# A change to a kernel

A Trainium2 kernel in Tile for eight cores. Each change is traced through the code before it is run; then its result is given, and at the end why.

## The inputs

From the reference program:

~~~python
D_MODEL = 1024
BATCH = 1
SEQ = 1024
DEPTH = 1
HEAD_DIM = 64
BLOCK = 128
RMS_EPS = 1e-6
SUBLN_EPS = 1e-5
A_HEADS = 4
A_QK = A_HEADS * 2 * HEAD_DIM
A_WIDTH = A_HEADS * 2 * HEAD_DIM
B_HEADS = 8
B_KV_HEADS = 2
B_GROUP = B_HEADS // B_KV_HEADS
B_WIDTH = B_HEADS * HEAD_DIM
B_KV = B_KV_HEADS * HEAD_DIM
WINDOW = 128
C_HEADS = 8
C_WIDTH = C_HEADS * HEAD_DIM
N_BRANCH = 3
SPLITS = (A_QK, A_QK, A_WIDTH, A_WIDTH,
          B_WIDTH, B_KV, B_KV, B_WIDTH,
          C_WIDTH, C_WIDTH, C_WIDTH, C_HEADS, C_WIDTH,
          N_BRANCH * D_MODEL)
D_IN = sum(SPLITS)
kernel_name = "hybrid_diff_swa_fox_gated_block"
_drawn_inputs = setup_float32
def setup_float32(seed: int = 0) -> dict:
    key = jax.random.key(0)
    ks = jax.random.split(key, 16)
    f32 = jnp.float32
    nrm = lambda k, shape: jax.random.normal(k, shape, dtype=f32)
    return {
        "x": nrm(ks[0], (BATCH, SEQ, D_MODEL)),
        "norm_gain": 1.0 + 0.05 * nrm(ks[1], (DEPTH, D_MODEL)),
        "w_in": nrm(ks[2], (DEPTH, D_MODEL, D_IN)) * D_MODEL ** -0.5,
        "b_forget": 0.1 * nrm(ks[3], (DEPTH, C_HEADS)),
        "lambda_q1": 0.1 * nrm(ks[4], (DEPTH, HEAD_DIM)),
        "lambda_k1": 0.1 * nrm(ks[5], (DEPTH, HEAD_DIM)),
        "lambda_q2": 0.1 * nrm(ks[6], (DEPTH, HEAD_DIM)),
        "lambda_k2": 0.1 * nrm(ks[7], (DEPTH, HEAD_DIM)),
        "subln_gain": 1.0 + 0.05 * nrm(ks[8], (DEPTH, 2 * HEAD_DIM)),
        "sinks": 0.5 * nrm(ks[9], (DEPTH, B_HEADS)),
        "w_up_a": nrm(ks[10], (DEPTH, A_WIDTH, D_MODEL)) * A_WIDTH ** -0.5,
        "w_up_b": nrm(ks[11], (DEPTH, B_WIDTH, D_MODEL)) * B_WIDTH ** -0.5,
        "w_up_c": nrm(ks[12], (DEPTH, C_WIDTH, D_MODEL)) * C_WIDTH ** -0.5,
        "w_o": nrm(ks[13], (DEPTH, D_MODEL, D_MODEL)) * D_MODEL ** -0.5,
        "final_gain": 1.0 + 0.05 * nrm(ks[14], (D_MODEL,)),
    }
def setup_float32(seed=0):
    import zlib
    import numpy as np
    out = dict(_drawn_inputs(seed))
    spreads = {}
    factors = {'b_forget': 5.764,
     'lambda_k1': 7.219,
     'lambda_q2': 7.594,
     'lambda_k2': 2.919,
     'subln_gain': 4.479,
     'sinks': 8.0}
    for name, (base, spread) in spreads.items():
        noise = np.random.default_rng([zlib.crc32(name.encode()), seed]).standard_normal(out[name].shape)
        drawn = base * np.exp(spread * noise) if base else spread * noise
        out[name] = __import__('jax').numpy.asarray(drawn.astype(out[name].dtype))
    for name, factor in factors.items():
        out[name] = (out[name] * factor).astype(out[name].dtype)
    return out
def setup_inputs():
    return {k: jnp.asarray(v).astype(jnp.bfloat16) for k, v in setup_float32(0).items()}
~~~

## The kernel

This version passes the check below.

~~~python
import numpy as np
import ml_dtypes
import concourse.bass as bass
import concourse.tile as tile
from concourse import libnrt, mybir
BF = mybir.dt.bfloat16
F32 = mybir.dt.float32
ALU = mybir.AluOpType
ACT = mybir.ActivationFunctionType
AX = mybir.AxisListType
GROUPS = [list(range(8))]
NEG = -1.0e30
O_QA, O_KA, O_VA, O_GA = 0, 512, 1024, 1536
O_QB, O_KB, O_VB, O_GB = 2048, 2560, 2688, 2816
O_QC, O_KC, O_VC, O_FC, O_GC, O_GM = 3328, 3840, 4352, 4864, 4872, 5384
def input_shard_spec():
    return {"x": (None, ("core_a", "core_b", "hbm"), None)}
def _tables():
    p = np.arange(128)[:, None]
    f = np.arange(128)[None, :]
    rel = np.broadcast_to(np.arange(1024)[None, :] - 896.0, (128, 1024))
    triu = (p <= f)
    cols = np.concatenate([np.arange(8)[None, :] * 128.0 + p, np.broadcast_to(np.arange(8)[None, :] * 128.0, (128, 8))], axis=1)
    big = np.concatenate([rel, triu, cols], axis=1).astype(np.float32)
    masks = np.concatenate([np.where(f > p, NEG, 0.0), np.where(p > f, NEG, 0.0), triu], axis=1)
    j = np.arange(256)[None, :]
    dist = p - j + 128
    tb = np.where((dist >= 0) & (dist < 128), -dist, NEG)
    tb0 = tb.copy()
    tb0[:, :128] = NEG
    tabb = np.stack([tb0] + [tb] * 7)
    slope = np.array([[2.0 ** (-2.0 * (r // 2 + 1))] for r in range(8)], np.float32)
    bf = ml_dtypes.bfloat16
    return big, masks.astype(bf), tabb.astype(bf), slope, np.eye(128).astype(bf)
def kernel(tc, ins, outs):
    nc = tc.nc
    big_np, masks_np, tabb_np, slope_np, ident_np = _tables()
    big_d = nc.inline_tensor(big_np, name="c_big")
    masks_d = nc.inline_tensor(masks_np, name="c_masks")
    tabb_d = nc.inline_tensor(tabb_np, name="c_tabb")
    slope_d = nc.inline_tensor(slope_np, name="c_slope")
    ident_d = nc.inline_tensor(ident_np, name="c_ident")
    out = outs[0]
    w_in = ins["w_in"][0].rearrange("(c p) n -> p c n", p=128)
    pid_s = nc.sync.partition_id()
    with (
        tc.sbuf_pool(name="const", bufs=1) as cp,
        tc.sbuf_pool(name="work", bufs=2) as wp,
        tc.psum_pool(name="ps", bufs=1) as pp,
        nc.allow_non_contiguous_dma(reason="column slices"),
        nc.allow_low_precision(reason="bf16 operands"),
    ):
        V, S, G, T = nc.vector, nc.scalar, nc.gpsimd, nc.tensor
        def ct(shape, dt, name, tag=None):
            return cp.tile(shape, dt, name=name, tag=tag or name)
        def after(ins, *others, sync=True):
            cls = mybir.DependencyClass.Sync if sync else mybir.DependencyClass.NoSync
            for o in others:
                tc.add_manual_dep(ins.ins, o.ins.name, mybir.DependencyInfo(cls, mybir.DependencyReason.DATA))
            return ins
        def chain(prev, ins):
            if prev is not None:
                after(ins, prev, sync=False)
            return ins
        x_sb = ct([128, 1024], BF, "x_sb")
        nc.sync.dma_start(out=x_sb[:], in_=ins["x"][0])
        gain = ct([128, 1024], BF, "gain")
        nc.sync.dma_start(out=gain[:], in_=ins["norm_gain"][0].partition_broadcast(128))
        ident = ct([128, 128], BF, "ident")
        nc.gpsimd.dma_start(out=ident[:], in_=ident_d[:, :])
        wv = ct([128, 8, 193], BF, "wv")
        nc.sync.dma_start(out=wv[:, :, 0:128], in_=w_in[:, :, bass.ds((pid_s // 2) * 128 + O_VA, 128)])
        nc.sync.dma_start(out=wv[:, :, 128:192], in_=w_in[:, :, bass.ds(pid_s * 64 + O_VC, 64)])
        nc.sync.dma_start(out=wv[:, :, 192:193], in_=w_in[:, :, bass.ds(pid_s + O_FC, 1)])
        bfor = ct([128, 1], BF, "bfor")
        nc.sync.dma_start(out=bfor[:], in_=ins["b_forget"][0:1, bass.ds(pid_s, 1)].partition_broadcast(128))
        ones = ct([128, 128], F32, "ones")
        G.memset(ones[:], 1.0)
        onesb = ct([128, 128], BF, "onesb")
        G.memset(onesb[:], 1.0)
        hl = ct([128, 8, 2, 64], BF, "hl")
        G.memset(hl[:], 0.0)
        vs = ct([128, 8, 194], BF, "vs")
        G.memset(vs[:, :, 128:129], 1.0)
        G.memset(vs[:, :, 193:194], 1.0)
        mhalf = ct([128, 4], F32, "mhalf")
        G.memset(mhalf[:], -0.5)
        junk = wp.tile([128, 1024], BF, name="junk", tag="junk", bufs=1)
        ss = ct([128, 1], F32, "ss")
        S.activation(junk[:], x_sb[:], ACT.Square, accum_out=ss[:])
        xg = wp.tile([128, 1024], BF, name="xg", tag="jk2")
        V.tensor_tensor(xg[:], x_sb[:], gain[:], ALU.mult)
        ms = ct([128, 1], F32, "ms")
        V.tensor_scalar(ms[:], ss[:], 1.0 / 1024, 1e-6, ALU.mult, ALU.add)
        rstd = ct([128, 1], F32, "rstd")
        G.tensor_tensor(rstd[:], ms[:], mhalf[:, 0:1], ALU.pow)
        xn = wp.tile([128, 1024], BF, name="xn", tag="jk2")
        V.tensor_scalar(xn[:], xg[:], rstd[:], None, ALU.mult)
        ht = ct([128, 8, 128], BF, "ht")
        htf = ht[:].rearrange("p c s -> p (c s)")
        for k, nm in enumerate(("pst", "po")):
            pst = pp.tile([128, 512], BF, name=nm, tag=nm)
            for c in range(4):
                T.transpose(pst[:, c * 128:(c + 1) * 128], xn[:, (k * 4 + c) * 128:(k * 4 + c + 1) * 128], ident[:])
            (S.copy if k else V.tensor_copy)(htf[:, k * 512:k * 512 + 512], pst[:])
        hta_t = ct([128, 2, 8, 4, 128], BF, "hta")
        hta = [hta_t[:, k] for k in range(2)]
        hold = ct([128, 1], F32, "hold")
        with tc.collective(replica_groups=GROUPS, shared_outs=[hta[0][:], hta[1][:]], sems=2) as cc:
            incs = []
            for k in range(2):
                incs.append(cc.remote_dma_broadcast_einops(
                    hta[k][:].rearrange("p r c s -> p r (c s)"), htf[:, k * 512:(k + 1) * 512],
                    remote_sem=cc.sems[k], repeat="R p f -> S p R f"))
            held = tc.keep_in_program_order(G.memset(hold[:], 0.0))
            for k in range(2):
                cc.wait_inc(cc.sems[k], incs[k], acquire=[hta[k][:]])
        def load(dst, src):
            return after(nc.sync.dma_start(out=dst, in_=src), held)
        def hx(sb, c):
            return hta[c // 4][:, sb, c % 4, :]
        wqk = ct([128, 8, 256], BF, "wqk")
        for k, off in enumerate((O_KA, O_KC, O_QA, O_QC)):
            load(wqk[:, :, k * 64:(k + 1) * 64], w_in[:, :, bass.ds(pid_s * 64 + off, 64)])
        slope = ct([128, 1], F32, "slope")
        load(slope[:], slope_d[bass.ds(pid_s, 1), :].partition_broadcast(128))
        big = ct([128, 1168], F32, "big")
        load(big[:], big_d[:, :])
        rel, triu, cols = big[:, 0:1024], big[:, 1024:1152], big[:, 1152:1168]
        masks = ct([128, 384], BF, "masks")
        load(masks[:], masks_d[:, :])
        maskq, maskk, triub = masks[:, 0:128], masks[:, 128:256], masks[:, 256:384]
        tabb = ct([128, 256], BF, "tabb")
        load(tabb[:], tabb_d[bass.ds(pid_s, 1), :, :].rearrange("o p n -> (o p) n"))
        sink = ct([128, 8], BF, "sink")
        load(sink[:], ins["sinks"][0].partition_broadcast(128))
        htp = ct([128, 2, 512], BF, "htp")
        for k in range(2):
            nc.sync.dma_start(out=htp[:, k, :], in_=hta[k][:].rearrange("p r c s -> p r (c s)")[:, bass.ds((pid_s + 7) % 8, 1), :].rearrange("p o f -> p (o f)"))
        wkvb = ct([128, 8, 256], BF, "wkvb")
        load(wkvb[:], w_in[:, :, O_KB:O_KB + 256])
        wqb = ct([128, 8, 512], BF, "wqb")
        load(wqb[:], w_in[:, :, O_QB:O_QB + 512])
        wg = ct([128, 8, 576], BF, "wg")
        for k, off in enumerate((O_GA, O_GB, O_GC)):
            load(wg[:, :, 384 + k * 64:448 + k * 64], w_in[:, :, bass.ds(pid_s * 64 + off, 64)])
        for b in (2, 1, 0):
            load(wg[:, :, b * 128:(b + 1) * 128], w_in[:, :, bass.ds(pid_s * 128 + O_GM + b * 1024, 128)])
        wup = {}
        for nm in ("b", "c", "a"):
            wup[nm] = ct([128, 4, 1024], BF, "wup_" + nm)
            load(wup[nm][:], ins["w_up_" + nm][0].rearrange("(c p) n -> p c n", p=128))
        wo = ct([128, 8, 1024], BF, "wo")
        for half in range(2):
            load(wo[:, half * 4:half * 4 + 4, :], ins["w_o"][0].rearrange("(c p) n -> p c n", p=128)[:, half * 4:half * 4 + 4, :])
        lam4 = ct([128, 4, 64], BF, "lam4")
        for k, nm in enumerate(("lambda_q1", "lambda_k1", "lambda_q2", "lambda_k2")):
            load(lam4[:, k, :], ins[nm][0].partition_broadcast(128))
        subg = ct([128, 128], BF, "subg")
        load(subg[:], ins["subln_gain"][0].partition_broadcast(128))
        fgain = ct([128, 1024], BF, "fgain", tag="gain")
        load(fgain[:], ins["final_gain"][:].partition_broadcast(128))
        def mm_tile():
            return pp.tile([128, 512], F32, name="mm", tag="mm", bufs=2)
        fz = ct([128, 8], F32, "fz")
        def sc_tile(nm):
            return pp.tile([128, 512], F32, name=nm, tag=nm, bufs=2)
        psv = [sc_tile(nm)[:].rearrange("p (b n) -> p b n", b=2) for nm in ("sa", "sa", "sc", "sc")]
        for kh in range(2):
            for sb in range(8):
                for c in range(4):
                    T.matmul(psv[sb // 2][:, sb % 2, 0:193], lhsT=hta[kh][:, sb, c, :], rhs=wv[:, kh * 4 + c, :],
                             start=kh == 0 and c == 0 and sb % 2 == 0, stop=kh == 1 and c == 3 and sb % 2 == 1)
        for g in range(4):
            V.tensor_scalar(fz[:, g * 2:g * 2 + 2], psv[g][:, :, 192], bfor[:], None, ALU.add)
            S.copy(vs[:, g * 2:g * 2 + 2, 0:128], psv[g][:, :, 0:128])
            S.copy(vs[:, g * 2:g * 2 + 2, 129:193], psv[g][:, :, 128:192])
        nab = ct([128, 8], F32, "nab")
        V.scalar_tensor_tensor(nab[:], fz[:], -1.0, fz[:], ALU.mult, ALU.min)
        ea = ct([128, 8], F32, "ea")
        S.activation(ea[:], nab[:], ACT.Exp)
        la = ct([128, 8], F32, "la")
        S.activation(la[:], ea[:], ACT.Ln, bias=1.0)
        nlogf = ct([128, 8], F32, "nlogf")
        mz = ct([128, 8], F32, "mz")
        V.tensor_scalar(mz[:], fz[:], 0.0, None, ALU.min)
        V.tensor_tensor(nlogf[:], la[:], mz[:], ALU.subtract)
        lhi = ct([128, 8], BF, "lhi")
        V.tensor_copy(lhi[:], nlogf[:])
        llo = ct([128, 8], BF, "llo")
        V.tensor_tensor(llo[:], nlogf[:], lhi[:], ALU.subtract)
        incl = ct([128, 8], F32, "incl")
        V.tensor_tensor_scan(incl[:], ones[:, 0:8], nlogf[:], 0.0, ALU.mult, ALU.add)
        excl = ct([128, 8], F32, "excl")
        V.tensor_tensor(excl[:], incl[:], nlogf[:], ALU.subtract)
        pse = pp.tile([128, 16], F32, name="po", tag="po")
        T.matmul(pse[:, 0:8], lhsT=ones[:], rhs=excl[:], start=True, stop=True)
        T.matmul(pse[:, 8:16], lhsT=ones[:], rhs=excl[:], start=True, stop=False)
        T.matmul(pse[:, 8:16], lhsT=triu, rhs=nlogf[:], start=False, stop=True)
        offc = ct([128, 16], F32, "offc")
        V.tensor_copy(offc[:], pse[:])
        cneg = ct([128, 1024], F32, "cneg")
        for half in range(2):
            ps = sc_tile("sa")
            for b in range(4):
                blk = half * 4 + b
                for k, part in enumerate((lhi, llo)):
                    T.matmul(ps[:, b * 128:(b + 1) * 128], lhsT=part[:, blk:blk + 1].to_broadcast([128, 128]),
                             rhs=triub, start=k == 0, stop=k == 1)
            V.tensor_tensor(cneg[:, half * 512:half * 512 + 512].rearrange("p (b k) -> p b k", b=4),
                            ps[:].rearrange("p (b k) -> p b k", b=4),
                            offc[:, half * 4:half * 4 + 4].unsqueeze(2).to_broadcast([128, 4, 128]), ALU.add)
        qT = ct([128, 1024], BF, "qT")
        kT = ct([128, 1024], BF, "kT")
        kts = []
        def qk(half):
            for w, dst in ((0, kT), (128, qT)):
                ps = mm_tile()
                for c in range(8):
                    T.matmul(ps[:].rearrange("p (a b) -> p a b", a=4), lhsT=wqk[:, c, w:w + 128],
                             rhs=hta[c // 4][:, half * 4:half * 4 + 4, c % 4, :], start=c == 0, stop=c == 7)
                if w:
                    S.mul(dst[:, half * 512:half * 512 + 512], ps[:], 0.125)
                else:
                    kts.append(V.tensor_copy(dst[:, half * 512:half * 512 + 512], ps[:]))
        accm = ct([128, 2, 8], F32, "accm")
        mxl = []
        def maxima(i):
            n = (i + 1) * 128
            for lo in range(0, n, 512):
                hi = min(n, lo + 512)
                w, last = hi - lo, hi == n
                psa, psc = sc_tile("sa"), sc_tile("sc")
                prev = None
                for ps, r in ((psc, 64), (psa, 0)):
                    prev = chain(prev, T.matmul(ps[:, 0:w], lhsT=qT[r:r + 64, i * 128:(i + 1) * 128], rhs=kT[r:r + 64, lo:hi], start=True, stop=not last))
                if last:
                    for ps in (psa, psc):
                        prev = chain(prev, T.matmul(ps[:, w - 128:w], lhsT=ident[:], rhs=maskq, start=False, stop=True))
                for h, ps, bias in ((0, psa, biasa[:, 1024 - n + lo:1024 - n + hi]), (1, psc, cneg[:, lo:hi])):
                    jk = wp.tile([128, 512], BF, name="jk", tag="jk")
                    acc = accm[:, h, i:i + 1]
                    mxl.append(V.tensor_tensor_reduce(jk[:, 0:w], ps[:, 0:w], bias, -1.0, acc if lo else 3.0e38, ALU.add, ALU.min, acc))
        qk(0)
        scol = ct([128, 16], F32, "scol")
        after(V.tensor_scalar(scol[:], cols, slope[:], None, ALU.mult), kts[0], sync=False)
        biasa = rel
        G.tensor_scalar(rel, rel, slope[:], None, ALU.mult)
        for i in range(4):
            maxima(i)
        qk(1)
        nsink = ct([128, 8], F32, "nsink")
        G.tensor_scalar(nsink[:], sink[:], -1.0, None, ALU.mult)
        negb = ct([128, 8], F32, "negb")
        rsb = ct([128, 8], F32, "rsb")
        pb = ct([128, 8, 256], BF, "pb")
        biasb = ct([128, 8, 256], BF, "biasb")
        for h in range(8):
            G.tensor_scalar(biasb[:, h, :], tabb[:], 2.0 ** (-(h + 1)), None, ALU.mult)
        def scores_b(t2):
            pl = sc_tile("sa")
            ph = sc_tile("sc")
            for k in range(2):
                t = t2 * 2 + k
                T.matmul(pl[:, k * 256:(k + 1) * 256], lhsT=qbT[0:64, t, :], rhs=kbT[0:64, t2, :], start=True, stop=True)
                T.matmul(ph[:, k * 256:(k + 1) * 256], lhsT=qbT[64:128, t, :], rhs=kbT[64:128, t2, :], start=True, stop=True)
            for k in range(2):
                for base, src in ((0, pl), (1, ph)):
                    h = (t2 * 2 + k) * 2 + base
                    tb = wp.tile([128, 256], F32, name="tb", tag="tb", bufs=2)
                    V.tensor_tensor_reduce(tb[:], src[:, k * 256:(k + 1) * 256], biasb[:, h, :], -1.0, nsink[:, h:h + 1],
                                           ALU.add, ALU.min, negb[:, h:h + 1])
                    S.activation(pb[:, h, :], tb[:], ACT.Exp, bias=negb[:, h:h + 1], scale=-1.0, accum_out=rsb[:, h:h + 1])
        maxima(4)
        maxima(5)
        qbT = ct([128, 4, 128], BF, "qbT")
        ps = mm_tile()
        for t in range(4):
            for c in range(8):
                T.matmul(ps[:, t * 128:(t + 1) * 128], lhsT=wqb[:, c, t * 128:(t + 1) * 128], rhs=ht[:, c, :], start=c == 0, stop=c == 7)
        S.mul(qbT[:].rearrange("p t s -> p (t s)"), ps[:], 0.125)
        kbT = ct([128, 2, 256], BF, "kbT")
        vb = ct([128, 2, 128], BF, "vb")
        ps = mm_tile()
        for blk, src in ((0, htp[:].rearrange("p k (c s) -> p (k c) s", c=4)), (1, ht[:])):
            for c in range(8):
                T.matmul(ps[:, blk * 128:(blk + 1) * 128], lhsT=wkvb[:, c, 0:128], rhs=src[:, c, :], start=c == 0, stop=c == 7)
            for c in range(8):
                T.matmul(ps[:, 256 + blk * 128:256 + (blk + 1) * 128], lhsT=src[:, c, :], rhs=wkvb[:, c, 128:256], start=c == 0, stop=c == 7)
        for kv in range(2):
            for dup in range(2):
                S.copy(kbT[dup * 64:dup * 64 + 64, kv, :], ps[kv * 64:kv * 64 + 64, 0:256])
        S.copy(vb[:].rearrange("p b k -> p (b k)"), ps[:, 256:512])
        scores_b(0)
        maxima(6)
        scores_b(1)
        maxima(7)
        esk = ct([128, 8], F32, "esk")
        V.tensor_tensor(esk[:], sink[:], negb[:], ALU.add)
        S.activation(esk[:], esk[:], ACT.Exp)
        rb = ct([128, 8], F32, "rb")
        V.tensor_tensor(rb[:], rsb[:], esk[:], ALU.add)
        V.reciprocal(rb[:], rb[:])
        yb_ps = pp.tile([128, 512], F32, name="yb_ps", tag="po")
        for hh in range(2):
            pst = pp.tile([128, 1024], BF, name="pst", tag="pst")
            for k in range(8):
                h, blk = hh * 4 + k // 2, k % 2
                T.transpose(pst[:, k * 128:(k + 1) * 128], pb[:, h, blk * 128:(blk + 1) * 128], ident[:])
            ptb = wp.tile([128, 1024], BF, name="ptb", tag="ptb")
            S.copy(ptb[:], pst[:])
            for k in range(8):
                h, blk = hh * 4 + k // 2, k % 2
                T.matmul(yb_ps[:, h * 64:(h + 1) * 64], lhsT=ptb[:, k * 128:(k + 1) * 128],
                         rhs=vb[:, blk, hh * 64:(hh + 1) * 64], start=blk == 0, stop=blk == 1)
        ybn = ct([128, 8, 64], BF, "ybn")
        V.tensor_tensor(ybn[:], yb_ps[:].rearrange("p (h d) -> p h d", h=8),
                        rb[:].unsqueeze(2).to_broadcast([128, 8, 64]), ALU.mult)
        nm = ct([128, 2, 8], F32, "nm")
        V.tensor_tensor(nm[:, 0, :], accm[:, 0, :], scol[:, 8:16], ALU.subtract)
        V.tensor_copy(nm[:, 1, :], accm[:, 1, :])
        nmv = nm[:].rearrange("p h i -> p i h")
        V.tensor_copy(hl[:, :, :, 0], nmv)
        V.tensor_tensor(hl[:, :, :, 1], nmv, hl[:, :, :, 0], ALU.subtract)
        mrow = ct([128, 1024], BF, "mrow")
        for half in range(2):
            ps = sc_tile("sa" if half else "sc")
            for b in range(4):
                T.matmul(ps[:, b * 128:(b + 1) * 128], lhsT=hl[:, half * 4 + b].rearrange("p h z -> p (h z)"), rhs=ident[:], start=True, stop=True)
            S.copy(mrow[:, half * 512:half * 512 + 512], ps[:])
        snd = ct([128, 8, 192], BF, "snd")
        pts = []
        for j in range(8):
            n = (8 - j) * 128
            pa = ct([128, n], BF, f"pa{j}")
            pc = ct([128, n], BF, f"pc{j}")
            pts.append((pa, pc))
            for lo in range(0, n, 512):
                hi = min(n, lo + 512)
                w, q0 = hi - lo, j * 128 + lo
                psa, psc = sc_tile("sa"), sc_tile("sc")
                prev = None
                for ps, r in ((psc, 64), (psa, 0)):
                    prev = chain(prev, T.matmul(ps[:, 0:w], lhsT=kT[r:r + 64, j * 128:(j + 1) * 128], rhs=qT[r:r + 64, q0:q0 + w], start=True, stop=False))
                for ps, r in ((psc, 64), (psa, 0)):
                    prev = chain(prev, T.matmul(ps[:, 0:w], lhsT=onesb[r:r + 64, :], rhs=mrow[r:r + 64, q0:q0 + w], start=False, stop=lo > 0))
                if lo == 0:
                    for ps in (psa, psc):
                        prev = chain(prev, T.matmul(ps[:, 0:128], lhsT=ident[:], rhs=maskk, start=False, stop=True))
                S.activation(pa[:, lo:hi], psa[:, 0:w], ACT.Exp, bias=scol[:, j:j + 1])
                S.activation(pc[:, lo:hi], psc[:, 0:w], ACT.Exp, bias=offc[:, 8 + j:9 + j])
            po = pp.tile([128, 194], F32, name="po", tag="po")
            for k in range(2):
                c0, c1 = (0, 129) if k == 0 else (129, 194)
                for jj in range(j + 1):
                    T.matmul(po[:, c0:c1], lhsT=pts[jj][k][:, (j - jj) * 128:(j - jj + 1) * 128], rhs=vs[:, jj, c0:c1],
                             start=jj == 0, stop=jj == j)
            rc = wp.tile([128, 2], F32, name="rc", tag="rc")
            V.reciprocal(rc[:, 0:1], po[:, 128:129])
            V.reciprocal(rc[:, 1:2], po[:, 193:194])
            V.tensor_scalar(snd[:, j, 0:128], po[:, 0:128], rc[:, 0:1], None, ALU.mult)
            V.tensor_scalar(snd[:, j, 128:192], po[:, 129:193], rc[:, 1:2], None, ALU.mult)
        gs2 = ct([128, 8, 384], BF, "gs2")
        def gm(b):
            for half in range(2):
                ps = mm_tile()
                for c in range(8):
                    T.matmul(ps[:].rearrange("p (a b) -> p a b", a=4), lhsT=wg[:, c, b * 128:(b + 1) * 128],
                             rhs=hta[c // 4][:, half * 4:half * 4 + 4, c % 4, :], start=c == 0, stop=c == 7)
                S.activation(gs2[:, half * 4:half * 4 + 4, b * 128:(b + 1) * 128],
                             ps[:].rearrange("p (a b) -> p a b", a=4), ACT.Tanh, scale=0.5)
        gm(2)
        gm(1)
        gs1 = ct([128, 8, 192], BF, "gs1")
        for k in range(4):
            ps = pp.tile([128, 2, 192], F32, name="mm", tag="mm", bufs=2)
            for sb in range(2):
                for c in range(8):
                    T.matmul(ps[:, sb, :], lhsT=hx(k * 2 + sb, c), rhs=wg[:, c, 384:576], start=c == 0, stop=c == 7)
            tg = wp.tile([128, 2, 192], BF, name="tg", tag="tg")
            S.activation(tg[:], ps[:], ACT.Tanh, scale=0.5)
            V.scalar_tensor_tensor(gs1[:, k * 2:k * 2 + 2, :], tg[:], 1.0, ps[:], ALU.add, ALU.mult)
        gm(0)
        lj = ct([128, 64], F32, "lj")
        ld = ct([128, 2], F32, "ld")
        after(V.tensor_tensor_reduce(lj[:], lam4[:, 0, :], lam4[:, 1, :], 1.0, 0.0, ALU.mult, ALU.add, ld[:, 0:1]), mxl[-1], sync=False)
        V.tensor_tensor_reduce(lj[:], lam4[:, 2, :], lam4[:, 3, :], 1.0, 0.0, ALU.mult, ALU.add, ld[:, 1:2])
        le = ct([128, 2], F32, "le")
        S.activation(le[:], ld[:], ACT.Exp)
        nlam = ct([128, 1], F32, "nlam")
        V.tensor_tensor(nlam[:], le[:, 1:2], le[:, 0:1], ALU.subtract)
        V.tensor_scalar(nlam[:], nlam[:], -0.2, None, ALU.add)
        sub8 = ct([128, 128], BF, "sub8")
        after(V.tensor_scalar(sub8[:], subg[:], 0.8, None, ALU.mult), mxl[-1], sync=False)
        def exchange(dst, src):
            with tc.collective(replica_groups=GROUPS, shared_outs=[dst[:]], sems=1) as cc:
                inc = cc.remote_dma_broadcast_einops(dst[:], src[:], remote_sem=cc.sems[0], rearrange="R p S f -> S p R f")
                cc.wait_inc(cc.sems[0], inc, acquire=[dst[:]])
        gr1 = ct([128, 8, 192], BF, "gr1")
        gr2 = ct([128, 8, 384], BF, "gr2")
        rcv = ct([128, 8, 192], BF, "rcv")
        exchange(rcv, snd)
        comb = ct([128, 4, 128], BF, "comb")
        rv = rcv[:, :, 0:128].rearrange("p (h m) f -> p h m f", m=2)
        V.scalar_tensor_tensor(comb[:], rv[:, :, 1, :], nlam[:], rv[:, :, 0, :], ALU.mult, ALU.add)
        sq = ct([128, 4, 128], BF, "sq")
        ms4 = ct([128, 4], F32, "ms4")
        for h in range(4):
            V.tensor_tensor_reduce(sq[:, h, :], comb[:, h, :], comb[:, h, :], 1.0, 0.0, ALU.mult, ALU.add, ms4[:, h:h + 1])
        V.tensor_scalar(ms4[:], ms4[:], 1.0 / 128, 1e-5, ALU.mult, ALU.add)
        rs4 = ct([128, 4], F32, "rs4")
        G.tensor_tensor(rs4[:], ms4[:], mhalf[:], ALU.pow)
        exchange(gr1, gs1)
        yb = ct([128, 512], BF, "yb")
        V.tensor_tensor(yb[:].rearrange("p (h d) -> p h d", h=8), ybn[:], gr1[:, :, 64:128], ALU.mult)
        sgA = ct([128, 4, 128], BF, "sgA")
        V.tensor_tensor(sgA[:].rearrange("p h (m f) -> p h m f", m=2),
                        gr1[:, :, 0:64].rearrange("p (h m) f -> p h m f", m=2),
                        sub8[:].rearrange("p (m f) -> p m f", m=2).unsqueeze(1).to_broadcast([128, 4, 2, 64]), ALU.mult)
        exchange(gr2, gs2)
        def up(nm, y, tag, tags):
            pst = pp.tile([128, 512], BF, name=tag, tag=tag)
            for c in range(4):
                T.transpose(pst[:, c * 128:(c + 1) * 128], y[:, c * 128:(c + 1) * 128], ident[:])
            yT = ct([128, 512], BF, "yT" + nm)
            S.copy(yT[:], pst[:])
            halves = []
            if tags == "mm":
                halves = [mm_tile()[:] for _ in range(2)]
            else:
                halves = [sc_tile(tags)[:] for _ in range(2)]
            for half in range(2):
                for dc in range(4):
                    d = (half * 4 + dc) * 128
                    for c in range(4):
                        T.matmul(halves[half][:, dc * 128:(dc + 1) * 128], lhsT=wup[nm][:, c, d:d + 128],
                                 rhs=yT[:, c * 128:(c + 1) * 128], start=c == 0, stop=c == 3)
            return halves
        ub = up("b", yb, "po", "mm")
        yc = ct([128, 512], BF, "yc")
        V.tensor_tensor(yc[:].rearrange("p (h d) -> p h d", h=8), rcv[:, :, 128:192], gr1[:, :, 128:192], ALU.mult)
        uc = up("c", yc, "pst", "sa")
        ya = ct([128, 512], BF, "ya")
        for h in range(4):
            V.scalar_tensor_tensor(ya[:, h * 128:(h + 1) * 128], comb[:, h, :], rs4[:, h:h + 1], sgA[:, h, :], ALU.mult, ALU.mult)
        ua = up("a", ya, "po", "sc")
        mrg = {nm: ct([128, 8, 128], BF, "mrg" + nm) for nm in "abc"}
        mT = ct([128, 8, 128], BF, "mT", tag="kT")
        for half in range(2):
            hs = slice(half * 4, half * 4 + 4)
            for nm, u, b in (("b", ub, 1), ("c", uc, 2), ("a", ua, 0)):
                V.scalar_tensor_tensor(mrg[nm][:, hs, :], gr2[:, hs, b * 128:(b + 1) * 128], 1.0,
                                       u[half].rearrange("p (a b) -> p a b", a=4), ALU.add, ALU.mult)
                if nm == "c":
                    V.tensor_tensor(mrg["b"][:, hs, :], mrg["b"][:, hs, :], mrg["c"][:, hs, :], ALU.add)
            V.tensor_tensor(mT[:, hs, :], mrg["a"][:, hs, :], mrg["b"][:, hs, :], ALU.add)
        o_sb = ct([128, 1024], F32, "o_sb", tag="cneg")
        og = wp.tile([128, 1024], F32, name="og", tag="ogt", bufs=1)
        oss = ct([128, 2], F32, "oss")
        for half in range(2):
            ps = mm_tile()
            for c in range(8):
                T.matmul(ps[:], lhsT=mT[:, c, :], rhs=wo[:, c, half * 512:(half + 1) * 512],
                         start=c == 0, stop=c == 7)
            V.scalar_tensor_tensor(o_sb[:, half * 512:(half + 1) * 512], ps[:], 0.25, x_sb[:, half * 512:(half + 1) * 512],
                                   ALU.mult, ALU.add)
            V.tensor_tensor(og[:, half * 512:(half + 1) * 512], o_sb[:, half * 512:(half + 1) * 512], fgain[:, half * 512:(half + 1) * 512], ALU.mult)
            S.activation(junk[:, half * 512:(half + 1) * 512], o_sb[:, half * 512:(half + 1) * 512], ACT.Square,
                         accum_out=oss[:, half:half + 1])
        oms = ct([128, 1], F32, "oms")
        V.tensor_tensor(oms[:], oss[:, 0:1], oss[:, 1:2], ALU.add)
        V.tensor_scalar(oms[:], oms[:], 1.0 / 1024, 1e-6, ALU.mult, ALU.add)
        orstd = ct([128, 1], F32, "orstd")
        G.tensor_tensor(orstd[:], oms[:], mhalf[:, 0:1], ALU.pow)
        fin = ct([128, 1024], BF, "fin", tag="qT")
        for k in range(4):
            q = slice(k * 256, (k + 1) * 256)
            if k % 2:
                S.mul(fin[:, q], og[:, q], orstd[:])
            else:
                V.tensor_scalar(fin[:, q], og[:, q], orstd[:], None, ALU.mult)
        every = ct([128, 4, 8, 256], BF, "every", tag="hta")
        with tc.collective(replica_groups=GROUPS, shared_outs=[every[:]], sems=4) as cc:
            for arm in tc.SwitchCoreId([mybir.EngineType.Pool]):
                rank = arm.logical % 8
                base = arm.logical - rank
                routes = []
                for r in range(8):
                    phys = libnrt.logical_to_physical_core_id(base + r, arm.node_id_4)
                    routes.append((phys, libnrt.CoreAddress.from_physical(phys)))
                p0, root = routes[0]
                for k in range(4):
                    cc.remote_dma(every[:, k, rank, :], fin[:, k * 256:(k + 1) * 256], remote_sem=cc.sems[k], pid=root.pnc,
                                  routing_id=root.rid, dma_engine_mask=libnrt.get_dma_mask_from_physical(routes[rank][0], p0))
                if rank == 0:
                    total = sum(libnrt.get_dma_mask_from_physical(p, p0).bit_count() for p, _ in routes)
                    for k in range(4):
                        cc.wait_inc(cc.sems[k], total, acquire=[every[:, k]])
        with tc.If(pid_s == 0):
            for k in range(4):
                nc.sync.dma_start(out=out[0].rearrange("(r p) f -> p r f", p=128)[:, :, k * 256:(k + 1) * 256], in_=every[:, k])
~~~

## The check

Each version is built for the chip and then run in the instruction-level simulator with its race detector on. The run must end, and the outputs must be finite and agree with the reference within bounds. A version can fail by a data race, a semaphore race, a deadlock, NaN or inf, wrong values, a read of memory that it has not written, or a refusal by the build. The simulator fills memory that was never written with NaN and refuses most reads of bytes that still belong to an earlier tile. Tile gives a tile its slot at its first write; tiles of one tag take their slots in the order in which the code first writes them, while other ready work may be reordered; a deadlock over slots is found when the kernel is built.

## Change 1, to the kernel above

~~~diff
--- before.py
+++ after.py
@@ -18,11 +18,12 @@
 def _tables():
     p = np.arange(128)[:, None]
     f = np.arange(128)[None, :]
-    rel = np.broadcast_to(np.arange(1024)[None, :] - 896.0, (128, 1024))
+    rel = np.arange(1024)[None, :] - 896.0
+    rel = np.where(rel > p, NEG, rel)
     triu = (p <= f)
     cols = np.concatenate([np.arange(8)[None, :] * 128.0 + p, np.broadcast_to(np.arange(8)[None, :] * 128.0, (128, 8))], axis=1)
     big = np.concatenate([rel, triu, cols], axis=1).astype(np.float32)
-    masks = np.concatenate([np.where(f > p, NEG, 0.0), np.where(p > f, NEG, 0.0), triu], axis=1)
+    masks = np.concatenate([np.where(f > p, NEG, 0.0), triu], axis=1)
     j = np.arange(256)[None, :]
     dist = p - j + 128
     tb = np.where((dist >= 0) & (dist < 128), -dist, NEG)
@@ -72,6 +73,9 @@
         nc.sync.dma_start(out=wv[:, :, 0:128], in_=w_in[:, :, bass.ds((pid_s // 2) * 128 + O_VA, 128)])
         nc.sync.dma_start(out=wv[:, :, 128:192], in_=w_in[:, :, bass.ds(pid_s * 64 + O_VC, 64)])
         nc.sync.dma_start(out=wv[:, :, 192:193], in_=w_in[:, :, bass.ds(pid_s + O_FC, 1)])
+        wqk = ct([128, 8, 256], BF, "wqk")
+        for k, off in ((0, O_KA), (1, O_KC)):
+            nc.sync.dma_start(out=wqk[:, :, k * 64:(k + 1) * 64], in_=w_in[:, :, bass.ds(pid_s * 64 + off, 64)])
         bfor = ct([128, 1], BF, "bfor")
         nc.sync.dma_start(out=bfor[:], in_=ins["b_forget"][0:1, bass.ds(pid_s, 1)].partition_broadcast(128))
         ones = ct([128, 128], F32, "ones")
@@ -81,61 +85,62 @@
         hl = ct([128, 8, 2, 64], BF, "hl")
         G.memset(hl[:], 0.0)
         vs = ct([128, 8, 194], BF, "vs")
-        G.memset(vs[:, :, 128:129], 1.0)
+        G.memset(vs[:, :, 0:1], 1.0)
         G.memset(vs[:, :, 193:194], 1.0)
         mhalf = ct([128, 4], F32, "mhalf")
         G.memset(mhalf[:], -0.5)
         junk = wp.tile([128, 1024], BF, name="junk", tag="junk", bufs=1)
-        ss = ct([128, 1], F32, "ss")
-        S.activation(junk[:], x_sb[:], ACT.Square, accum_out=ss[:])
+        ss = ct([128, 2], F32, "ss")
+        S.activation(junk[:, 0:512], x_sb[:, 0:512], ACT.Square, accum_out=ss[:, 0:1])
+        V.tensor_tensor_reduce(junk[:, 512:1024], x_sb[:, 512:1024], x_sb[:, 512:1024], 1.0, 1024e-6, ALU.mult, ALU.add, ss[:, 1:2])
+        ms = ct([128, 1], F32, "ms")
+        msl = V.tensor_tensor(ms[:], ss[:, 0:1], ss[:, 1:2], ALU.add)
         xg = wp.tile([128, 1024], BF, name="xg", tag="jk2")
-        V.tensor_tensor(xg[:], x_sb[:], gain[:], ALU.mult)
-        ms = ct([128, 1], F32, "ms")
-        V.tensor_scalar(ms[:], ss[:], 1.0 / 1024, 1e-6, ALU.mult, ALU.add)
+        after(V.tensor_tensor(xg[:], x_sb[:], gain[:], ALU.mult), msl, sync=False)
         rstd = ct([128, 1], F32, "rstd")
         G.tensor_tensor(rstd[:], ms[:], mhalf[:, 0:1], ALU.pow)
         xn = wp.tile([128, 1024], BF, name="xn", tag="jk2")
-        V.tensor_scalar(xn[:], xg[:], rstd[:], None, ALU.mult)
+        for k in range(2):
+            V.tensor_scalar(xn[:, k * 512:k * 512 + 512], xg[:, k * 512:k * 512 + 512], rstd[:], 32.0, ALU.mult, ALU.mult)
         ht = ct([128, 8, 128], BF, "ht")
         htf = ht[:].rearrange("p c s -> p (c s)")
-        for k, nm in enumerate(("pst", "po")):
-            pst = pp.tile([128, 512], BF, name=nm, tag=nm)
-            for c in range(4):
-                T.transpose(pst[:, c * 128:(c + 1) * 128], xn[:, (k * 4 + c) * 128:(k * 4 + c + 1) * 128], ident[:])
-            (S.copy if k else V.tensor_copy)(htf[:, k * 512:k * 512 + 512], pst[:])
-        hta_t = ct([128, 2, 8, 4, 128], BF, "hta")
-        hta = [hta_t[:, k] for k in range(2)]
+        for k, nm in enumerate(("pst", "po", "mm", "mm")):
+            pst = pp.tile([128, 256], BF, name=nm, tag=nm, bufs=2 if nm == "mm" else 1)
+            for c in range(2):
+                T.transpose(pst[:, c * 128:(c + 1) * 128], xn[:, (k * 2 + c) * 128:(k * 2 + c + 1) * 128], ident[:])
+            (S.copy if k % 2 else V.tensor_copy)(htf[:, k * 256:k * 256 + 256], pst[:])
+        hta_t = ct([128, 4, 8, 2, 128], BF, "hta", tag="hta")
+        hta = [hta_t[:, k] for k in range(4)]
         hold = ct([128, 1], F32, "hold")
-        with tc.collective(replica_groups=GROUPS, shared_outs=[hta[0][:], hta[1][:]], sems=2) as cc:
+        with tc.collective(replica_groups=GROUPS, shared_outs=[h[:] for h in hta], sems=4) as cc:
             incs = []
-            for k in range(2):
+            for k in range(4):
                 incs.append(cc.remote_dma_broadcast_einops(
-                    hta[k][:].rearrange("p r c s -> p r (c s)"), htf[:, k * 512:(k + 1) * 512],
+                    hta[k][:].rearrange("p r c s -> p r (c s)"), htf[:, k * 256:(k + 1) * 256],
                     remote_sem=cc.sems[k], repeat="R p f -> S p R f"))
             held = tc.keep_in_program_order(G.memset(hold[:], 0.0))
-            for k in range(2):
+            for k in range(4):
                 cc.wait_inc(cc.sems[k], incs[k], acquire=[hta[k][:]])
         def load(dst, src):
             return after(nc.sync.dma_start(out=dst, in_=src), held)
         def hx(sb, c):
-            return hta[c // 4][:, sb, c % 4, :]
-        wqk = ct([128, 8, 256], BF, "wqk")
-        for k, off in enumerate((O_KA, O_KC, O_QA, O_QC)):
+            return hta[c // 2][:, sb, c % 2, :]
+        for k, off in ((2, O_QA), (3, O_QC)):
             load(wqk[:, :, k * 64:(k + 1) * 64], w_in[:, :, bass.ds(pid_s * 64 + off, 64)])
         slope = ct([128, 1], F32, "slope")
         load(slope[:], slope_d[bass.ds(pid_s, 1), :].partition_broadcast(128))
         big = ct([128, 1168], F32, "big")
         load(big[:], big_d[:, :])
         rel, triu, cols = big[:, 0:1024], big[:, 1024:1152], big[:, 1152:1168]
-        masks = ct([128, 384], BF, "masks")
+        masks = ct([128, 256], BF, "masks")
         load(masks[:], masks_d[:, :])
-        maskq, maskk, triub = masks[:, 0:128], masks[:, 128:256], masks[:, 256:384]
+        maskq, triub = masks[:, 0:128], masks[:, 128:256]
         tabb = ct([128, 256], BF, "tabb")
         load(tabb[:], tabb_d[bass.ds(pid_s, 1), :, :].rearrange("o p n -> (o p) n"))
         sink = ct([128, 8], BF, "sink")
         load(sink[:], ins["sinks"][0].partition_broadcast(128))
-        htp = ct([128, 2, 512], BF, "htp")
-        for k in range(2):
+        htp = ct([128, 4, 256], BF, "htp")
+        for k in range(4):
             nc.sync.dma_start(out=htp[:, k, :], in_=hta[k][:].rearrange("p r c s -> p r (c s)")[:, bass.ds((pid_s + 7) % 8, 1), :].rearrange("p o f -> p (o f)"))
         wkvb = ct([128, 8, 256], BF, "wkvb")
         load(wkvb[:], w_in[:, :, O_KB:O_KB + 256])
@@ -166,15 +171,45 @@
         def sc_tile(nm):
             return pp.tile([128, 512], F32, name=nm, tag=nm, bufs=2)
         psv = [sc_tile(nm)[:].rearrange("p (b n) -> p b n", b=2) for nm in ("sa", "sa", "sc", "sc")]
-        for kh in range(2):
+        for kh in range(4):
             for sb in range(8):
-                for c in range(4):
-                    T.matmul(psv[sb // 2][:, sb % 2, 0:193], lhsT=hta[kh][:, sb, c, :], rhs=wv[:, kh * 4 + c, :],
-                             start=kh == 0 and c == 0 and sb % 2 == 0, stop=kh == 1 and c == 3 and sb % 2 == 1)
+                for c in range(2):
+                    T.matmul(psv[sb // 2][:, sb % 2, 0:193], lhsT=hta[kh][:, sb, c, :], rhs=wv[:, kh * 2 + c, :],
+                             start=kh == 0 and c == 0 and sb % 2 == 0, stop=kh == 3 and c == 1 and sb % 2 == 1)
         for g in range(4):
             V.tensor_scalar(fz[:, g * 2:g * 2 + 2], psv[g][:, :, 192], bfor[:], None, ALU.add)
-            S.copy(vs[:, g * 2:g * 2 + 2, 0:128], psv[g][:, :, 0:128])
-            S.copy(vs[:, g * 2:g * 2 + 2, 129:193], psv[g][:, :, 128:192])
+            S.copy(vs[:, g * 2:g * 2 + 2, 1:193], psv[g][:, :, 0:192])
+        qT = ct([128, 1024], BF, "qT")
+        kT = ct([128, 1024], BF, "kT")
+        kts = []
+        def qk(half):
+            for w, dst in ((0, kT), (128, qT)):
+                ps = mm_tile()
+                for c in range(8):
+                    T.matmul(ps[:].rearrange("p (a b) -> p a b", a=4), lhsT=wqk[:, c, w:w + 128],
+                             rhs=hta[c // 2][:, half * 4:half * 4 + 4, c % 2, :], start=c == 0, stop=c == 7)
+                if w:
+                    S.mul(dst[:, half * 512:half * 512 + 512], ps[:], 0.125)
+                else:
+                    kts.append(V.tensor_copy(dst[:, half * 512:half * 512 + 512], ps[:]))
+        accm = ct([128, 2, 8], F32, "accm")
+        mxl = []
+        def maxima(i):
+            n = (i + 1) * 128
+            for lo in range(0, n, 512):
+                hi = min(n, lo + 512)
+                w, last = hi - lo, hi == n
+                psa, psc = sc_tile("sa"), sc_tile("sc")
+                prev = None
+                for ps, r in ((psc, 64), (psa, 0)):
+                    prev = chain(prev, T.matmul(ps[:, 0:w], lhsT=qT[r:r + 64, i * 128:(i + 1) * 128], rhs=kT[r:r + 64, lo:hi], start=True, stop=not (last and r)))
+                if last:
+                    chain(prev, T.matmul(psc[:, w - 128:w], lhsT=ident[:], rhs=maskq, start=False, stop=True))
+                for h, ps, bias in ((0, psa, biasa[:, 1024 - n + lo:1024 - n + hi]), (1, psc, cneg[:, lo:hi])):
+                    jk = wp.tile([128, 512], BF, name="jk", tag="jk")
+                    acc = accm[:, h, i:i + 1]
+                    mxl.append(V.tensor_tensor_reduce(jk[:, 0:w], ps[:, 0:w], bias, -1.0, acc if lo else 3.0e38, ALU.add, ALU.min, acc))
+        qk(0)
         nab = ct([128, 8], F32, "nab")
         V.scalar_tensor_tensor(nab[:], fz[:], -1.0, fz[:], ALU.mult, ALU.min)
         ea = ct([128, 8], F32, "ea")
@@ -210,38 +245,6 @@
             V.tensor_tensor(cneg[:, half * 512:half * 512 + 512].rearrange("p (b k) -> p b k", b=4),
                             ps[:].rearrange("p (b k) -> p b k", b=4),
                             offc[:, half * 4:half * 4 + 4].unsqueeze(2).to_broadcast([128, 4, 128]), ALU.add)
-        qT = ct([128, 1024], BF, "qT")
-        kT = ct([128, 1024], BF, "kT")
-        kts = []
-        def qk(half):
-            for w, dst in ((0, kT), (128, qT)):
-                ps = mm_tile()
-                for c in range(8):
-                    T.matmul(ps[:].rearrange("p (a b) -> p a b", a=4), lhsT=wqk[:, c, w:w + 128],
-                             rhs=hta[c // 4][:, half * 4:half * 4 + 4, c % 4, :], start=c == 0, stop=c == 7)
-                if w:
-                    S.mul(dst[:, half * 512:half * 512 + 512], ps[:], 0.125)
-                else:
-                    kts.append(V.tensor_copy(dst[:, half * 512:half * 512 + 512], ps[:]))
-        accm = ct([128, 2, 8], F32, "accm")
-        mxl = []
-        def maxima(i):
-            n = (i + 1) * 128
-            for lo in range(0, n, 512):
-                hi = min(n, lo + 512)
-                w, last = hi - lo, hi == n
-                psa, psc = sc_tile("sa"), sc_tile("sc")
-                prev = None
-                for ps, r in ((psc, 64), (psa, 0)):
-                    prev = chain(prev, T.matmul(ps[:, 0:w], lhsT=qT[r:r + 64, i * 128:(i + 1) * 128], rhs=kT[r:r + 64, lo:hi], start=True, stop=not last))
-                if last:
-                    for ps in (psa, psc):
-                        prev = chain(prev, T.matmul(ps[:, w - 128:w], lhsT=ident[:], rhs=maskq, start=False, stop=True))
-                for h, ps, bias in ((0, psa, biasa[:, 1024 - n + lo:1024 - n + hi]), (1, psc, cneg[:, lo:hi])):
-                    jk = wp.tile([128, 512], BF, name="jk", tag="jk")
-                    acc = accm[:, h, i:i + 1]
-                    mxl.append(V.tensor_tensor_reduce(jk[:, 0:w], ps[:, 0:w], bias, -1.0, acc if lo else 3.0e38, ALU.add, ALU.min, acc))
-        qk(0)
         scol = ct([128, 16], F32, "scol")
         after(V.tensor_scalar(scol[:], cols, slope[:], None, ALU.mult), kts[0], sync=False)
         biasa = rel
@@ -282,7 +285,7 @@
         kbT = ct([128, 2, 256], BF, "kbT")
         vb = ct([128, 2, 128], BF, "vb")
         ps = mm_tile()
-        for blk, src in ((0, htp[:].rearrange("p k (c s) -> p (k c) s", c=4)), (1, ht[:])):
+        for blk, src in ((0, htp[:].rearrange("p k (c s) -> p (k c) s", c=2)), (1, ht[:])):
             for c in range(8):
                 T.matmul(ps[:, blk * 128:(blk + 1) * 128], lhsT=wkvb[:, c, 0:128], rhs=src[:, c, :], start=c == 0, stop=c == 7)
             for c in range(8):
@@ -343,12 +346,12 @@
                 for ps, r in ((psc, 64), (psa, 0)):
                     prev = chain(prev, T.matmul(ps[:, 0:w], lhsT=kT[r:r + 64, j * 128:(j + 1) * 128], rhs=qT[r:r + 64, q0:q0 + w], start=True, stop=False))
                 for ps, r in ((psc, 64), (psa, 0)):
-                    prev = chain(prev, T.matmul(ps[:, 0:w], lhsT=onesb[r:r + 64, :], rhs=mrow[r:r + 64, q0:q0 + w], start=False, stop=lo > 0))
-                if lo == 0:
-                    for ps in (psa, psc):
-                        prev = chain(prev, T.matmul(ps[:, 0:128], lhsT=ident[:], rhs=maskk, start=False, stop=True))
+                    prev = chain(prev, T.matmul(ps[:, 0:w], lhsT=onesb[r:r + 64, :], rhs=mrow[r:r + 64, q0:q0 + w], start=False, stop=True))
                 S.activation(pa[:, lo:hi], psa[:, 0:w], ACT.Exp, bias=scol[:, j:j + 1])
                 S.activation(pc[:, lo:hi], psc[:, 0:w], ACT.Exp, bias=offc[:, 8 + j:9 + j])
+                if lo == 0:
+                    for pt in (pa, pc):
+                        G.affine_select(pt[:, 0:128], pt[:, 0:128], pattern=[[1, 128]], compare_op=ALU.is_ge, fill=0.0, base=0, channel_multiplier=-1)
             po = pp.tile([128, 194], F32, name="po", tag="po")
             for k in range(2):
                 c0, c1 = (0, 129) if k == 0 else (129, 194)
@@ -356,9 +359,9 @@
                     T.matmul(po[:, c0:c1], lhsT=pts[jj][k][:, (j - jj) * 128:(j - jj + 1) * 128], rhs=vs[:, jj, c0:c1],
                              start=jj == 0, stop=jj == j)
             rc = wp.tile([128, 2], F32, name="rc", tag="rc")
-            V.reciprocal(rc[:, 0:1], po[:, 128:129])
+            V.reciprocal(rc[:, 0:1], po[:, 0:1])
             V.reciprocal(rc[:, 1:2], po[:, 193:194])
-            V.tensor_scalar(snd[:, j, 0:128], po[:, 0:128], rc[:, 0:1], None, ALU.mult)
+            V.tensor_scalar(snd[:, j, 0:128], po[:, 1:129], rc[:, 0:1], None, ALU.mult)
             V.tensor_scalar(snd[:, j, 128:192], po[:, 129:193], rc[:, 1:2], None, ALU.mult)
         gs2 = ct([128, 8, 384], BF, "gs2")
         def gm(b):
@@ -366,7 +369,7 @@
                 ps = mm_tile()
                 for c in range(8):
                     T.matmul(ps[:].rearrange("p (a b) -> p a b", a=4), lhsT=wg[:, c, b * 128:(b + 1) * 128],
-                             rhs=hta[c // 4][:, half * 4:half * 4 + 4, c % 4, :], start=c == 0, stop=c == 7)
+                             rhs=hta[c // 2][:, half * 4:half * 4 + 4, c % 2, :], start=c == 0, stop=c == 7)
                 S.activation(gs2[:, half * 4:half * 4 + 4, b * 128:(b + 1) * 128],
                              ps[:].rearrange("p (a b) -> p a b", a=4), ACT.Tanh, scale=0.5)
         gm(2)
@@ -418,50 +421,60 @@
                         gr1[:, :, 0:64].rearrange("p (h m) f -> p h m f", m=2),
                         sub8[:].rearrange("p (m f) -> p m f", m=2).unsqueeze(1).to_broadcast([128, 4, 2, 64]), ALU.mult)
         exchange(gr2, gs2)
-        def up(nm, y, tag, tags):
-            pst = pp.tile([128, 512], BF, name=tag, tag=tag)
+        def flip(nm, y, tag):
+            pst = pp.tile([128, 512], BF, name=tag, tag=tag, bufs=2 if tag in ("sa", "sc") else 1)
             for c in range(4):
                 T.transpose(pst[:, c * 128:(c + 1) * 128], y[:, c * 128:(c + 1) * 128], ident[:])
             yT = ct([128, 512], BF, "yT" + nm)
             S.copy(yT[:], pst[:])
-            halves = []
-            if tags == "mm":
-                halves = [mm_tile()[:] for _ in range(2)]
-            else:
-                halves = [sc_tile(tags)[:] for _ in range(2)]
+            return yT
+        def up(nm, yT, halves):
             for half in range(2):
                 for dc in range(4):
                     d = (half * 4 + dc) * 128
                     for c in range(4):
                         T.matmul(halves[half][:, dc * 128:(dc + 1) * 128], lhsT=wup[nm][:, c, d:d + 128],
                                  rhs=yT[:, c * 128:(c + 1) * 128], start=c == 0, stop=c == 3)
-            return halves
-        ub = up("b", yb, "po", "mm")
+        def gate(dst, u, half, b):
+            hs = slice(half * 4, half * 4 + 4)
+            V.scalar_tensor_tensor(dst[:, hs, :], gr2[:, hs, b * 128:(b + 1) * 128], 1.0,
+                                   u[half].rearrange("p (a b) -> p a b", a=4), ALU.add, ALU.mult)
         yc = ct([128, 512], BF, "yc")
         V.tensor_tensor(yc[:].rearrange("p (h d) -> p h d", h=8), rcv[:, :, 128:192], gr1[:, :, 128:192], ALU.mult)
-        uc = up("c", yc, "pst", "sa")
         ya = ct([128, 512], BF, "ya")
         for h in range(4):
             V.scalar_tensor_tensor(ya[:, h * 128:(h + 1) * 128], comb[:, h, :], rs4[:, h:h + 1], sgA[:, h, :], ALU.mult, ALU.mult)
-        ua = up("a", ya, "po", "sc")
+        yTb = flip("b", yb, "po")
+        yTc = flip("c", yc, "pst")
+        yTa = flip("a", ya, "sc")
+        ub = [mm_tile()[:] for _ in range(2)]
+        uc = [sc_tile("sa")[:] for _ in range(2)]
+        ua = [sc_tile("sc")[:] for _ in range(2)]
+        up("b", yTb, ub)
+        up("c", yTc, uc)
+        up("a", yTa, ua)
         mrg = {nm: ct([128, 8, 128], BF, "mrg" + nm) for nm in "abc"}
         mT = ct([128, 8, 128], BF, "mT", tag="kT")
         for half in range(2):
+            gate(mrg["b"], ub, half, 1)
+        for half in range(2):
+            gate(mrg["c"], uc, half, 2)
+        V.tensor_tensor(mrg["b"][:], mrg["b"][:], mrg["c"][:], ALU.add)
+        for half in range(2):
             hs = slice(half * 4, half * 4 + 4)
-            for nm, u, b in (("b", ub, 1), ("c", uc, 2), ("a", ua, 0)):
-                V.scalar_tensor_tensor(mrg[nm][:, hs, :], gr2[:, hs, b * 128:(b + 1) * 128], 1.0,
-                                       u[half].rearrange("p (a b) -> p a b", a=4), ALU.add, ALU.mult)
-                if nm == "c":
-                    V.tensor_tensor(mrg["b"][:, hs, :], mrg["b"][:, hs, :], mrg["c"][:, hs, :], ALU.add)
+            gate(mrg["a"], ua, half, 0)
             V.tensor_tensor(mT[:, hs, :], mrg["a"][:, hs, :], mrg["b"][:, hs, :], ALU.add)
         o_sb = ct([128, 1024], F32, "o_sb", tag="cneg")
         og = wp.tile([128, 1024], F32, name="og", tag="ogt", bufs=1)
         oss = ct([128, 2], F32, "oss")
-        for half in range(2):
-            ps = mm_tile()
-            for c in range(8):
-                T.matmul(ps[:], lhsT=mT[:, c, :], rhs=wo[:, c, half * 512:(half + 1) * 512],
-                         start=c == 0, stop=c == 7)
+        pso = [mm_tile() for _ in range(2)]
+        for ch in range(2):
+            for half in range(2):
+                for c in range(ch * 4, ch * 4 + 4):
+                    T.matmul(pso[half][:], lhsT=mT[:, c, :], rhs=wo[:, c, half * 512:(half + 1) * 512],
+                             start=c == 0, stop=c == 7)
+        for half in range(2):
+            ps = pso[half]
             V.scalar_tensor_tensor(o_sb[:, half * 512:(half + 1) * 512], ps[:], 0.25, x_sb[:, half * 512:(half + 1) * 512],
                                    ALU.mult, ALU.add)
             V.tensor_tensor(og[:, half * 512:(half + 1) * 512], o_sb[:, half * 512:(half + 1) * 512], fgain[:, half * 512:(half + 1) * 512], ALU.mult)
~~~

### Trace

1. Hunks, in order.
 - `rel` gets NEG where `rel > p`; `masks` shrinks to 256 columns and `maskk` goes.
 - `wqk` is declared early, and its K slices load before the collective.
 - The ones column of `vs` moves from 128 to 0.
 - `ss` has two columns, with a new VectorE reduce; the factor 32 moves into `xn`.
 - The transposes use four PSUM tiles (`pst`, `po`, `mm`, `mm`).
 - `hta` is split in four, with `sems=4`; `htp`, `hx`, V, `qk` and `gm` are re-indexed.
 - `qk`, `maxima` and `qk(0)` move up; the mask matmul on `psa` goes.
 - In the j loop the mask matmuls give way to `G.affine_select` after the exponentials.
 - `po` columns are renumbered.
 - The tail is split into `flip`, `up`, `gate` and `pso`.

2. Norm. Does the new arithmetic equal the old? `ss[:, 0:1]` is the square sum of columns 0..511. `ss[:, 1:2]` is the rest plus 1024e-6. `ms` is therefore 1024·(mean + 1e-6), its power -0.5 is the old `rstd` over 32, and `rstd[:], 32.0, ALU.mult, ALU.mult` restores it. The `junk` halves are disjoint. The `after(..., msl, sync=False)` edge points back to an earlier VectorE instruction, so no cycle arises.

3. Transposes and broadcast. For k=0, chunks 0,1 go to `htf[:, 0:256]`; k=1 gives 2,3; k=3 gives 6,7 at 768:1024. Each `pst` is 512 bytes per partition, within a bank. Tag `mm` keeps `bufs=2`, so the banks are 2+2+2+1+1 = 8. `hta_t` is 4·8·2·128·2 = 16384 bytes, the same as `every`, which later takes the tag. Piece k travels under `cc.sems[k]` with `incs[k]`, and `range(4)` waits on each separately, so no piece can satisfy another's wait.

4. Readers of `hta`. Chunk c sits at `hta[c // 2][:, sb, c % 2]`. In the V loop, kh=3, c=1 pairs with `wv[:, 7, :]`; kh=0 with 0 and 1. `start` is true once per bank, at kh=0, c=0, even sb. The odd sb then finds clear bits in its own columns and overwrites, as the Trainium skill's PSUM page describes. `htp` viewed with c=2 gives chunk order k·2+c, matching `wkvb[:, c]`.

5. `wqk`. K slices 0:128 are written by the early sync DMAs and Q slices 128:256 by `load`. `qk` reads 0:128 and 128:256. All 256 columns have a writer before the first read.

6. `vs`. `S.copy(vs[..., 1:193], psv[g][:, :, 0:192])` puts A values at 1:129 and C values at 129:193; the ones columns are 0 and 193. `po[:, 0:129]` then has the A denominator at 0 and values at 1:129; C has values at 129:193 and its denominator at 193. The reciprocals and multiplies use exactly these.

7. `maxima`. With i=0, columns 896..1023 give `rel` = kk, masked for kk > p. With i=7, n=1024, lo=512: `biasa[:, 512:1024]`, `rel` = kk − 896, masked only inside the last block. So A's row maximum stays causal, and NEG times a slope of at least 2^-8 remains hugely negative. For `psa`, `not (last and r)` gives stop=True at r=0; `psc` leaves the group open when last, and the `maskq` matmul closes it. `biasa` and `cneg` are bound before the first call, `maxima(0)`.

8. `masks`. `masks_np` is 128+128 columns, the tile 256, and `triub` is 128:256. No `maskk` reader remains.

9. `affine_select`. Its value is f − p with `is_ge`: query f at or after key p keeps its number, others get 0. The tile is SBUF, legal for GpSimd. It follows both exponentials and precedes the `po` matmuls through the tracked tiles `pa`, `pc`; j=0..7 each select columns 0:128 at lo=0.

10. What do the exponentials now see above the diagonal? Formerly `maskk` added NEG first, so they gave 0. Now for `pc` the argument is s(k,q) + `offc[:, 8+j]`[p] + `mrow`[q]. `offc[:, 8:16]` is the inclusive running sum C_k of `nlogf`, by the `ones`/`excl` and `triu`/`nlogf` matmuls. `mrow` carries −max over causal keys of (s + C_k). For q the first query of a block, that maximum is near C of that query plus a few units. At p=127 the argument is about the sum of 127 `nlogf` values, give or take score terms.

11. Size of that sum. `nlogf` is softplus(−z), where z is a normed row times `w_in` scaled by 1024^-0.5, so about unit variance, plus a `b_forget` of spread about 0.58. At bias 0 the mean is about 0.81, so 127 values sum to about 102; a head with negative bias goes higher. Scores have spread about 1. The fp32 exponential overflows just above 88.7. With eight heads and eight diagonal blocks, some element passes that comfortably, and `S.activation(pc[:, lo:hi], psc..., ACT.Exp, ...)` writes +inf in bf16.

12. Does A do likewise? Its largest term is slope 0.25·127 ≈ 32 plus scores: finite. The excess is C's alone.

13. Is the infinity erased? `affine_select` fills 0 by selection, so if the infinity is tolerated, the matmuls see zeros and the output is right. But it is stored in `pc` and then read by GpSimd, so it does turn up on the way. The Trainium skill does not say how such an intermediate is judged.

14. Tail. `flip("a", ya, "sc")` takes one `sc` slot, then `ua` takes two; the second waits for the copy into `yTa`, which waits on nothing later. The `pso` tiles take `mm` after the `ub` gates, which read only `ub` and `gr2`. `pso[0]` and `pso[1]` are separate banks, each with start at c=0 and stop at c=7, so interleaving is harmless. `mT` chunks 0..3 come from half 0, as ch=0 reads.

15. Weighing. Layout, semaphores, slots and ordering close. The one finding is the unmasked C exponential, infinite for these inputs on any schedule, hidden from the output by the later selection. The forecast is a failure by inf on the way; the remaining doubt is whether an infinity that is overwritten with 0 counts.

Verdict before the run: it produces NaN or inf (chance of passing: 36 in 100).

### Result

The version produced NaN or inf.

~~~text
concourse.bass_interp.WorkerFailure: Worker process crashed during simulation: 1 (exit code 1), 4 (exit code 1), 5 (exit code 1), 8 (exit code 1)
Worker 1 raised bass_rust.NonfiniteError: dt.float32@sc_687_set:[[512, 128], [1, 512]]_acted has 682 nonfinite elements, 1.0406494140625%
(The other workers' errors are in this exception's `raised`, and on stderr.)
~~~

## Trying a fix

Steps 10 and 11 found it: the 682 nonfinite elements of worker 1's float32 `sc` tile, 512 wide, are `psc` exponentials above the diagonal. The repair must mask `psc` before `ACT.Exp`; `maskq` as `lhsT` against `ident` supplies the transposed mask. Step 12 leaves `psa` finite.

~~~diff
--- before.py
+++ after.py
@@ -347,10 +347,11 @@
                     prev = chain(prev, T.matmul(ps[:, 0:w], lhsT=kT[r:r + 64, j * 128:(j + 1) * 128], rhs=qT[r:r + 64, q0:q0 + w], start=True, stop=False))
                 for ps, r in ((psc, 64), (psa, 0)):
-                    prev = chain(prev, T.matmul(ps[:, 0:w], lhsT=onesb[r:r + 64, :], rhs=mrow[r:r + 64, q0:q0 + w], start=False, stop=True))
+                    prev = chain(prev, T.matmul(ps[:, 0:w], lhsT=onesb[r:r + 64, :], rhs=mrow[r:r + 64, q0:q0 + w], start=False, stop=not (lo == 0 and r)))
+                if lo == 0:
+                    chain(prev, T.matmul(psc[:, 0:128], lhsT=maskq, rhs=ident[:], start=False, stop=True))
                 S.activation(pa[:, lo:hi], psa[:, 0:w], ACT.Exp, bias=scol[:, j:j + 1])
                 S.activation(pc[:, lo:hi], psc[:, 0:w], ACT.Exp, bias=offc[:, 8 + j:9 + j])
                 if lo == 0:
-                    for pt in (pa, pc):
-                        G.affine_select(pt[:, 0:128], pt[:, 0:128], pattern=[[1, 128]], compare_op=ALU.is_ge, fill=0.0, base=0, channel_multiplier=-1)
+                    G.affine_select(pa[:, 0:128], pa[:, 0:128], pattern=[[1, 128]], compare_op=ALU.is_ge, fill=0.0, base=0, channel_multiplier=-1)
             po = pp.tile([128, 194], F32, name="po", tag="po")
             for k in range(2):
~~~

`psc` gains NEG exactly where key p exceeds query f, so its exponentials there are 0, and the open group closes with the mask matmul. `pa` keeps the selection and stays near exp(32 plus scores), which is finite. No tile, slot or table grows. The remaining risk is a fault in `affine_select` or in the regrouped tail that the early stop hid; the trace of both closes, so passing is likely. Chance of passing: 87 in 100.

The patched version passed the check.

The run confirms that masking `psc` before `ACT.Exp` removes the overflow; the patched version was not run on a chip. It is a cure: the argument is about -1e30 there and the result 0. It gives up the move to `G.affine_select` for `pc` and brings back one mask matmul for each j. `pa` keeps the selection. The remaining hunks passed together and were not tested one by one.

## Why change 1 failed

The rule comes from the message: the simulator raises `NonfiniteError` on a ScalarE result itself, before anything later can overwrite it. Before the change, `maskk` put NEG into both score tiles ahead of `ACT.Exp`.

On a chip the infinity would be stored in `pc` and replaced by `fill=0.0` before the `po` matmuls (not run), so only the checker objects.

The trace in hindsight. The forecast was right. Steps 10 and 11 decided it. Step 12 holds as well: the patched version still leaves `psa` unmasked before its exponential, and it passes.

Step 11 is false of the simulator in "writes +inf in bf16": the message names a `dt.float32` result, so the check struck at the activation's result, before bf16 storage.

Step 13 is false in "it is stored in `pc` and then read by GpSimd, so it does turn up on the way": in the failing simulation it counted already at the exponential. That settles the doubt left open in steps 13 and 15: an infinity in an activation's result that would be overwritten with 0 still fails the check.

To carry over. When a causal mask moves from before an exponential to after it, bound the argument at the masked positions, where the subtracted maximum does not cover them; in this simulator an overflow there fails even if a later select would erase it.
